# A change to a kernel

A Trainium2 kernel in raw Bass. Each change is traced through the code before it is run; then its result is given, and at the end why.

## The inputs

From the reference program:

~~~python
D_MODEL = 1024
BATCH = 1
SEQ = 256
DEPTH = 1
D_MIX = D_MODEL
D_LRU = D_MIX // 2
N_LRU_BLOCKS = 8
LRU_BLOCK = D_LRU // N_LRU_BLOCKS
CONV_WIDTH = 4
RG_C = 8.0
N_HEADS = 8
HEAD_DIM = (D_MIX - D_LRU) // N_HEADS
D_ATTN = N_HEADS * HEAD_DIM
ROT_DIM = HEAD_DIM // 4
ROPE_THETA = 500000.0
MOBA_BLOCK = 256
MOBA_TOPK = 3
Q_CHUNK = 8
MEM_LEN = 256
N_XHEADS = 4
XHEAD_DIM = D_MODEL // N_XHEADS
N_GROUPS = 4
EXPERTS_PER_GROUP = 8
N_EXPERTS = N_GROUPS * EXPERTS_PER_GROUP
EXPERT_TOPK = 2
D_FF_EXPERT = D_MODEL // 2
MOE_ROWS = 128
D_IN = 2 * D_LRU + 3 * D_ATTN
EPS = 1e-6
kernel_name = 'hymba_rglru_moba_hmoe_block'
~~~

The reference program's inputs, by name, type and shape:

~~~text
x: float32 [1, 256, 1024]
mem: float32 [1, 256, 1024]
norm_mix: float32 [1, 1024]
w_in: float32 [1, 1024, 2560]
conv_w: float32 [1, 4, 512]
conv_b: float32 [1, 512]
w_rg: float32 [1, 8, 64, 64]
b_rg: float32 [1, 512]
w_ig: float32 [1, 8, 64, 64]
b_ig: float32 [1, 512]
lru_lambda: float32 [1, 512]
norm_lru_out: float32 [1, 512]
norm_attn_out: float32 [1, 512]
w_out: float32 [1, 1024, 1024]
norm_cross: float32 [1, 1024]
norm_mem: float32 [1, 1024]
w_xq: float32 [1, 1024, 1024]
w_xkv: float32 [1, 1024, 2048]
w_xo: float32 [1, 1024, 1024]
norm_ffn: float32 [1, 1024]
w_router_group: float32 [1, 1024, 4]
b_router_group: float32 [1, 4]
w_router_expert: float32 [1, 1024, 32]
b_router_expert: float32 [1, 32]
w_gate_up: float32 [1, 32, 1024, 1024]
w_down: float32 [1, 32, 512, 1024]
norm_final: float32 [1024]
~~~

## The kernel

This version passes the check below. Parts that the changes do not touch are left out, as marked.

~~~python
from contextlib import ExitStack
import concourse.bass as bass
import numpy as np
from concourse import mybir
F32 = mybir.dt.float32
F32R = mybir.dt.float32r
I32 = mybir.dt.int32
ALU = mybir.AluOpType
ACT = mybir.ActivationFunctionType
AX = mybir.AxisListType
P = 128
D = 1024
S = 256
NH = S // P
KC = D // P
DL = 512
CT = DL // P
CONV = 4
HEADS = 8
HD = 64
HALF_ROT = 8
XH = 4
XHD = 256
GROUPS = 4
EXPERTS = 32
PER_GROUP = EXPERTS // GROUPS
FF = 512
EPS = 1e-6
UNIT = 4096
UNITS = 12
SLOTS = 32
BATCH = P // SLOTS
BATCHES = EXPERTS // BATCH
BIG = 1e30
GELU_IN = 0.7978845608028654
GELU_CUBE = 0.044715
EXPERT_UNITS = [(9, 10, 11), (6, 7, 8), (0, 1, 2), (3, 4, 5)]
STREAM = ["x_lru", "q", "k", "v", "g_lru", "xk0", "xk1", "out_lru", "out_attn", "xv0",
          "xq0", "xq1", "xv1", "xo0", "xo1"]
BY_COLUMNS = {"x_lru", "g_lru", "xk0", "xk1", "xq0", "xq1"}
HALVES = 2 * len(STREAM)
HALF = UNIT // 2
RAW = 4
UNIT_11_AT = 14
MIXER_DONE_AT = 24
SLOTS_W = 3
LAST_JOB = ["xl0", "xl1", None, "q1", None, "k1", None, "v1", "gl0", "gl1", "xk0", "xk1", "xk2", "xk3",
            "out1", "out5", "out3", "out7", None, "xv1", "xq0", "xq1", "xq2", "xq3", None, "xv3",
            None, "xo1", None, "xo3"]
PARAMS = {}
# ... lines 51 to 54 left out
N_PARAMS = sum(n for _, n in PARAMS.values())
N_ROUTES = GROUPS + EXPERTS
CONSTS = {}
# ... lines 58 to 60 left out
N_CONSTS = sum(n for _, n in CONSTS.values())
def constants():
    t = np.zeros((P, N_CONSTS), np.float32)
    def put(name, value):
        a, n = CONSTS[name]
        t[:, a:a + n] = value
# ... lines 67 to 79 left out
def lay_out_params(inputs):
    return np.concatenate([np.asarray(inputs[name]).reshape(n, P) for name, (_, n) in PARAMS.items()]).T
def lay_out_dense(inputs):
    def columns(name, a):
        return np.asarray(inputs[name])[0].reshape(KC, P, -1).transpose(1, 0, 2)[:, :, a:a + 512]
# ... lines 85 to 89 left out
        name, part = STREAM[m // 2], m % 2
# ... lines 91 to 99 left out
def lay_out_experts(inputs):
    gate_up = np.asarray(inputs["w_gate_up"])[0].reshape(EXPERTS, 2, CT, P, 2 * FF).transpose(0, 3, 1, 2, 4)
    down = np.asarray(inputs["w_down"])[0].reshape(EXPERTS, CT, P, 2, 512).transpose(0, 2, 3, 1, 4)
    return np.concatenate([gate_up.reshape(EXPERTS, P, 2 * UNIT), down.reshape(EXPERTS, P, UNIT)], axis=2)
def lay_out_late(inputs):
    router = np.concatenate([np.asarray(inputs["w_router_group"])[0], np.asarray(inputs["w_router_expert"])[0]], axis=1)
    bias = np.concatenate([np.asarray(inputs["b_router_group"]), np.asarray(inputs["b_router_expert"])], axis=1)
    blocks = np.zeros((P, 2, CT, P), np.float32)
    for n, name in enumerate(("w_rg", "w_ig")):
        w = np.asarray(inputs[name])[0]
        for b in range(w.shape[0]):
            r = HD * (b % 2)
            blocks[r:r + HD, n, b // 2, r:r + HD] = w[b]
    return np.concatenate([router.reshape(KC, P, N_ROUTES).transpose(1, 0, 2).reshape(P, -1),
                           np.broadcast_to(bias, (P, N_ROUTES)), blocks.reshape(P, -1)], axis=1)
JOBS = []
# ... lines 116 to 136 left out
BANKS = 8
OVER = 384
ACC_BANKS = (0, 1, 2, 3)
LATE = {"xo0": 6, "xo1": 7, "xo2": 4, "xo3": 5, "Tf0": 6, "Tf1": 7, "Tf2": 4, "Tf3": 5, "Tf4": 4,
        "route0": 6, "route1": 7, "rank0": 6, "rank1": 6, "over": 6}
BANK_OF, FILLS, FREED_BEFORE, FREED_AFTER = {}, {}, {}, {}
# ... lines 143 to 149 left out
READS_IN_A = list(_reads)
def block_kernel(nc, x, mem, dense, w_expert, norm_final, early, late, out):
    with ExitStack() as ctx:
        def sb(name, shape, dt=F32):
            return ctx.enter_context(nc.sbuf_tensor(name, shape, dt))[:]
        def sem(name):
            return ctx.enter_context(nc.semaphore(name))
        with (nc.sbuf_tensor("landing", [P, 2 * UNIT], F32) as landing,
              nc.sbuf_tensor("split_w", [P, 3 * UNIT], F32R) as split_w,
              nc.sbuf_tensor("split_act", [P, 2 * UNIT], F32R) as split_act,
              nc.sbuf_tensor("work", [P, 4 * UNIT], F32) as work):
# ... lines 161 to 166 left out
        xg = sb("xg", [P, KC, P])
# ... lines 168 to 170 left out
        take, gtake = (small[:, a:a + NH * P].rearrange("p (h e s) -> p h e s", h=NH, e=BATCH) for a in (0, 2 * P))
# ... lines 172 to 177 left out
        gates = sb("gates", [P, NH, EXPERTS])
# ... lines 179 to 182 left out
        psum = ctx.enter_context(nc.psum_tensor("psum", [P, BANKS, 512], F32))[:]
        def unit(u):
            return ring[:, u * UNIT:(u + 1) * UNIT]
        def scratch(u, off, n):
            return work[:, (u - 7) * UNIT + off:(u - 7) * UNIT + off + n]
        def spare(u, off, n):
            return ring[:, u * UNIT + off:u * UNIT + off + n]
        def const(name):
            a, n = CONSTS[name]
            return ctab[:, a:a + n]
        def param(name, c=None):
            a, n = PARAMS[name][0] + N_CONSTS, PARAMS[name][1]
            return ctab[:, a:a + n] if c is None else ctab[:, a + c:a + c + 1]
        def bank(b):
            return psum[:, b, :]
        def pb(job):
            return bank(BANK_OF[job])
        ident, ones, iota = const("ident"), const("ones"), const("iota")
        cos = const("cos").rearrange("p (h r) -> p h r", h=NH)
        sin = const("sin").rearrange("p (h r) -> p h r", h=NH)
        def tiles(ap, c=CT):
            return ap.rearrange("p (c t) -> p c t", c=c)
# ... lines 205 to 210 left out
        PAD = S + CONV - 1
# ... lines 212 to 234 left out
        def pair(src, off, c):
            return tuple(src[:, off + HALF * part:off + HALF * part + HALF].rearrange("p (c t) -> p c t", c=c)
                         for part in range(2))
        def slot(m, c):
            return pair(split_w, UNIT * (m % SLOTS_W), c)
# ... lines 240 to 245 left out
        def raw(m, c):
            return landing[:, HALF * (m % RAW):HALF * (m % RAW) + HALF].rearrange("p (c t) -> p c t", c=c)
        def chunks_of(m):
            return KC if STREAM[m // 2] in BY_COLUMNS else CT
        def rt(n, m=EXPERTS):
            return small[:, 256 + 64 * n:256 + 64 * n + NH * m].rearrange("p (h e) -> p h e", h=NH)
        logit = small[:, 640:712].rearrange("p (h e) -> p h e", h=NH)
# ... lines 253 to 255 left out
        def half_source(m):
            return dense[m].rearrange("p (c n) -> p c n", c=chunks_of(m))
# ... lines 258 to 269 left out
        dve_step, act_step, pool_step = sem("dve_step"), sem("act_step"), sem("pool_step")
# ... lines 271 to 287 left out
        slots_found, taken, gtaken = sem("slots_found"), sem("taken"), sem("gtaken")
        gathered, xg_ready = sem("gathered"), sem("xg_ready")
        turned, give_ready = sem("turned"), sem("give_ready")
# ... lines 291 to 313 left out
        SS, MS, RS = 0, 16, 32
        SUB, FINAL = 8, 12
        LATE_SS = SS + 8
        def expert_gu(j, part):
            return unit(EXPERT_UNITS[j][part]).rearrange("p (c n) -> p c n", c=CT)
        def expert_down(j):
            return unit(EXPERT_UNITS[j][2]).rearrange("p (s c n) -> p s c n", s=2, c=CT)
        def await_fill(eng, job):
            eng.wait_ge(filled[BANK_OF[job]], FILLS[job])
        def await_read(eng, job):
            eng.wait_ge(freed[BANK_OF[job]], FREED_AFTER[job])
        def await_first_read(eng, job):
            eng.wait_ge(freed[BANK_OF[job]], FREED_BEFORE[job] + 1)
        def await_split(eng, m):
            eng.wait_ge(w_lo, m + 1)
        def await_half_used(eng, m):
            if LAST_JOB[m]:
                await_fill(eng, LAST_JOB[m])
            else:
                eng.wait_ge(half_used, sum(j is None for j in LAST_JOB[:m + 1]))
        block = ctx.enter_context(nc.Block())
        @block.sync
        def _(sp):
            def load_expert(e, j, part, sides=range(2)):
                u = EXPERT_UNITS[j][part]
                for side in sides:
                    n = slice(HALF * side, HALF * side + HALF)
                    sp.dma_start(unit(u)[:, n], w_expert[e][:, UNIT * part:UNIT * part + UNIT][:, n]
                                 ).then_inc(loaded[u][side], 16)
            def load_part(e, j, part):
                u = EXPERT_UNITS[j][part]
                sp.dma_start(unit(u), w_expert[e][:, UNIT * part:UNIT * part + UNIT]).then_inc(loaded[u][1], 16)
            def load_unit(u, sides=range(2)):
                j = [u in units for units in EXPERT_UNITS].index(True)
                load_expert(j, j, EXPERT_UNITS[j].index(u), sides)
            def load_whole(e, j):
                u = EXPERT_UNITS[j][0]
                sp.dma_start(ring[:, u * UNIT:(u + 3) * UNIT], w_expert[e]).then_inc(whole_loaded[j], 16)
            def load_half(m):
                if m >= RAW:
                    await_split(sp, m - RAW)
                sp.dma_start(raw(m, chunks_of(m)), half_source(m)).then_inc(raw_loaded[m % RAW], 16)
# ... lines 356 to 400 left out
            for h in range(NH):
                await_read(sp, f"route{h}")
            sp.dma_start(gain_final, norm_final.partition_broadcast(P)).then_inc(gain_loaded, 16)
            def refill_gate_up(g, j, by_sides):
                for part in range(2):
                    sp.wait_ge(gu_used, 4 * BATCH * g + (4 * (j - BATCH) + 2 * part + 2))
                    if by_sides and part:
                        load_expert(BATCH * g + j, j, part)
                    else:
                        load_part(BATCH * g + j, j, part)
            def refill_down(g, j, by_sides):
                sp.wait_ge(y_done, 2 * BATCH * g + (2 * (j - BATCH) + 2))
                if by_sides:
                    load_expert(BATCH * g + j, j, 2)
                else:
                    load_part(BATCH * g + j, j, 2)
            def refill(g, last):
                for j in range(BATCH - 2 if last else BATCH):
                    refill_gate_up(g, j, False)
                    refill_down(g, j, False)
                if last:
                    refill_gate_up(g, BATCH - 2, False)
                    refill_gate_up(g, BATCH - 1, False)
                    refill_down(g, BATCH - 2, False)
                    refill_down(g, BATCH - 1, True)
# ... lines 426 to 430 left out
            refill(BATCHES - 1, True)
            await_read(sp, "over")
            over = sp.value_load(flag[0:1, 0:1])
            with sp.If(over > 0):
                sp.wait_ge(scattered, 2 * NH * BATCHES)
                with sp.Fori(0, EXPERTS) as e:
                    sp.wait_ge(ov_added, NH * e + 1)
# ... lines 438 to 443 left out
        def _(pe):
            mm, tr = nc.tensor.matmul, nc.tensor.transpose
            def begin(job):
                if FREED_BEFORE[job]:
                    pe.wait_ge(freed[BANK_OF[job]], FREED_BEFORE[job])
                return pb(job)
            def end(ins, job):
                ins.then_inc(filled[BANK_OF[job]], 1)
            def turn(prefix, src, cs=range(4)):
                for c in cs:
                    b = begin(f"{prefix}{c}")
                    for k in range(2):
                        for h in range(NH):
                            i = tr(b[:, 256 * k + P * h:256 * k + P * h + P],
                                   src[:, h, (2 * c + k) * P:(2 * c + k + 1) * P], ident)
                    end(i, f"{prefix}{c}")
# ... lines 460 to 473 left out
            def tokens_of(src, k, h):
                return src[:, k, h] if len(src.shape) == 4 else src[:, k, P * h:P * h + P]
# ... lines 476 to 490 left out
            def tokens_whole(m, jobs, src, turned=None):
                tokens(m, jobs, src, 0, last=False, turned=turned)
                tokens(m + 1, jobs, src, CT, first=False, turned=turned)
# ... lines 494 to 520 left out
            def score(n, tok, keys, out_ap):
                r = slice(HD * (n % 2), HD * (n % 2) + HD)
                return mm(out_ap, qkT[r, n // 2, tok], qkT[r, CT + n // 2, keys], start=True, stop=True)
# ... lines 524 to 608 left out
            for m in range(2):
                for c in range(2):
                    b = begin(f"Txp{2 * m + c}")
                    for k in range(2):
                        for h in range(NH):
                            i = tr(b[:, 256 * k + P * h:256 * k + P * h + P],
                                   xp[:, h, 2 * c + k, P * m:P * m + P], ident)
                    end(i, f"Txp{2 * m + c}")
            tokens(25, ["xv2", "xv3"], ms_, CT, first=False, halves=(1,))
            for c in range(4):
                await_read(pe, f"Txp{c}")
            for n in range(XH):
                for h in range(NH):
                    await_read(pe, f"xv{2 * (n // 2) + h}")
                b = begin(f"xpv{n}")
                for k in range(2):
                    for m in range(2):
                        i = mm(b[:, 256 * k:256 * k + 256], xv[:, m, XHD * n + P * k:XHD * n + P * k + P],
                               xpT[:, m, n, :], start=m == 0, stop=m == 1)
                end(i, f"xpv{n}")
            def open_sum(h, cb):
                b = ACC_BANKS[2 * h + cb]
                pe.wait_ge(freed[b], READS_IN_A[b])
                mm(bank(b), ident, res[:, h, 512 * cb:512 * cb + 512], start=True, stop=True, skip_group_check=True)
            def turn_late(job, h, ks):
                b = begin(job)
                for n, k in enumerate(ks):
                    i = tr(b[:, P * n:P * n + P], res[:, h, P * k:P * k + P], ident)
                end(i, job)
            def route(h, part):
                if part == 0:
                    begin(f"route{h}")
                for k in range(CT):
                    i = mm(pb(f"route{h}")[:, 0:N_ROUTES], xT[part][:, k, P * h:P * h + P],
                           router[:, CT * part + k, :], start=part == 0 and k == 0, stop=part == 1 and k == CT - 1)
                if part:
                    end(i, f"route{h}")
            tokens_whole(26, ["xo0", "xo1"], os_, "xpv")
            tokens(28, ["xo2", "xo3"], os_, 0, last=False, halves=(0,))
# ... lines 648 to 654 left out
            for c in (0, 1):
                await_read(pe, f"Tf{c}")
            route(0, 0)
            route(1, 0)
            await_read(pe, "Tf2")
            route(0, 1)
            tokens(28, ["xo2", "xo3"], os_, 0, last=False, halves=(1,))
            tokens(29, ["xo2", "xo3"], os_, CT, first=False, halves=(1,))
            picked = rt(4)
            pe.wait_ge(chosen, 1)
            end(mm(begin("rank0")[:, 0:EXPERTS], const("before"), picked[:, 0], start=True, stop=True), "rank0")
            open_sum(0, 0)
            await_read(pe, "xo3")
            turn_late("Tf3", 1, (4, 5))
            turn_late("Tf4", 1, (6, 7))
            open_sum(1, 0)
            for c in (3, 4):
                await_read(pe, f"Tf{c}")
            route(1, 1)
            begin("rank1")
            mm(pb("rank1")[:, 0:EXPERTS], ones, picked[:, 0], start=True, stop=False)
            GATHER, HY, GU = 4, 6, 7
            def gather_first(h, part, ks):
                for k in ks:
                    c = CT * part + k
                    i = mm(bank(GATHER + part)[:, P * k:P * k + P], res[:, h, P * c:P * c + P], ntake[:, h],
                           start=h == 0 and k == 0, stop=h == NH - 1, skip_group_check=True)
                if h and ks[-1] == CT - 1:
                    i.then_inc(gathered, 1)
            pe.wait_ge(first_taken, 1)
            for part in range(2):
                gather_first(0, part, range(CT))
            pe.wait_ge(chosen, 2)
            end(mm(pb("rank1")[:, 0:EXPERTS], const("before"), picked[:, 1], start=False, stop=True), "rank1")
            for h in range(NH):
                await_read(pe, f"route{h}")
                await_read(pe, f"rank{h}")
            picked_all = rt(4)
            begin("over")
            for h in range(NH):
                i = mm(pb("over")[:, OVER:OVER + EXPERTS], ones, picked_all[:, h], start=h == 0, stop=h == NH - 1)
            end(i, "over")
            def scatter(g, cb, halves):
                pe.wait_ge(y_act, 2 * BATCH * g + (2 * BATCH + cb - 1))
                pe.wait_ge(y_dve, 2 * BATCH * g + (2 * BATCH + cb - 1))
                for h in halves:
                    mm(bank(ACC_BANKS[2 * h + cb]), give[:, P * h:P * h + P], ybuf[:, 512 * cb:512 * cb + 512],
                       start=False, stop=True, skip_group_check=True).then_inc(scattered, 1)
            def turn_over(n):
                for _ in range(n):
                    mm(bank(GATHER + 1)[:, 0:P], ident, ident, start=True, stop=True, skip_group_check=True)
            def gather(part, ks):
                for k in ks:
                    for h in range(NH):
                        c = CT * part + k
                        i = mm(bank(GATHER + part)[:, P * k:P * k + P], res[:, h, P * c:P * c + P],
                               ntake[:, h], start=h == 0, stop=h == NH - 1)
                if ks[-1] == CT - 1:
                    i.then_inc(gathered, 1)
            def await_unit(g, j, part, passes):
                u = EXPERT_UNITS[j][part]
                if passes is None:
                    if part == 0:
                        pe.wait_ge(whole_loaded[j], 16 * g - 16)
                else:
                    if passes == 0:
                        pe.wait_ge(loaded[u][0], 16)
                    pe.wait_ge(loaded[u][1], 16 * passes + 16)
            def gate_up(g, j, passes, more=lambda: gather(1, range(2, CT))):
                half = bank(GU)[:, 256 * (j % 2):256 * (j % 2) + 256]
                for part in range(2):
                    if j == 0:
                        if part:
                            more()
                        pe.wait_ge(xg_ready, 2 * g + (1 + part))
                    w = expert_gu(j, part).rearrange("p c (two n) -> p c two n", two=2)
                    await_unit(g, j, part, passes)
                    for k in range(CT):
                        for strip in range(BATCH):
                            i = mm(half[SLOTS * strip:SLOTS * strip + SLOTS],
                                   xg[:, CT * part + k, SLOTS * j:SLOTS * j + SLOTS],
                                   w[:, k, :, P * strip:P * strip + P],
                                   start=part == 0 and k == 0, stop=part == 1 and k == CT - 1,
                                   tile_position=(0, SLOTS * strip))
                        if k % 2:
                            i.then_inc(gu_used, 1)
            def turn_gates(g):
                pe.wait_ge(gtaken, g + 1)
                for h in range(NH):
                    i = tr(bank(HY)[:, P * h:P * h + P], gtake[:, h].rearrange("p e s -> p (e s)"), ident)
                i.then_inc(turned, 1)
                pe.wait_ge(give_ready, g + 1)
            def await_y(n):
                pe.wait_ge(y_act, n)
                pe.wait_ge(y_dve, n)
            def turn_hidden(g, j):
                pe.wait_ge(hid_ready, BATCH * g + (j + 1))
                tr(bank(HY)[:, 256:256 + P], hid, ident).then_inc(hid_turned, 1)
            def down(g, j, side):
                w = expert_down(j)
                for k in range(CT):
                    for strip in range(BATCH):
                        i = mm(bank((HY, GATHER)[side])[SLOTS * strip:SLOTS * strip + SLOTS, 0:P],
                               hidTs[j % 2][:, SLOTS * k:SLOTS * k + SLOTS], w[:, side, k, P * strip:P * strip + P],
                               start=k == 0, stop=k == CT - 1, tile_position=(0, SLOTS * strip))
                i.then_inc(y_done, 1)
            def down_whole(g, j, passes):
                await_unit(g, j, 2, passes)
                for side in range(2):
                    down(g, j, side)
            def begin_group(g):
                pe.wait_ge(taken, g + 1)
                gather(0, range(CT))
                gather(1, range(2))
            def expert(g, j, passes):
                n = BATCH * g + (j + 1)
                gate_up(g, j, passes)
                finish_expert(g, j, passes)
            def finish_expert(g, j, passes):
                n = BATCH * g + (j + 1)
                if j:
                    await_y(2 * n - 2)
                else:
                    turn_gates(g)
                turn_hidden(g, j)
                pe.wait_ge(hidT_ready, n)
                down_whole(g, j, passes)
            def first_group():
                pe.wait_ge(taken, 1)
                gather_first(1, 0, range(CT))
                gather_first(1, 1, range(2))
                gate_up(0, 0, 0, lambda: gather_first(1, 1, range(2, CT)))
                pe.wait_ge(late_sumsq, 2 * NH)
                open_sum(0, 1)
                finish_expert(0, 0, 0)
                gate_up(0, 1, 0)
                open_sum(1, 1)
                finish_expert(0, 1, 0)
                for j in range(2, BATCH):
                    expert(0, j, 0)
                for cb in range(2):
                    scatter(0, cb, range(NH))
            def group(g, passes):
                begin_group(g)
                for j in range(BATCH):
                    expert(g, j, passes)
                for cb in range(2):
                    scatter(g, cb, range(NH))
            first_group()
            group(1, 1)
            with pe.Fori(2, BATCHES - 1) as g:
                group(g, None)
            g = BATCHES - 1
            begin_group(g)
            expert(g, 0, 2)
            expert(g, 1, 2)
            gate_up(g, 2, 2)
            await_y(2 * (EXPERTS - 2))
            turn_hidden(g, 2)
            gate_up(g, 3, 2)
            pe.wait_ge(hidT_ready, EXPERTS - 1)
            turn_hidden(g, 3)
            turn_over(4)
            pe.wait_ge(hidT_ready, EXPERTS)
            down_whole(g, 2, 2)
# ... lines 820 to 827 left out
            scatter(g, 1, range(NH))
            await_read(pe, "over")
            over = pe.value_load(flag[0:1, 0:1])
            with pe.If(over > 0):
                pe.wait_ge(ov_normed, 1)
                for half in range(2):
# ... lines 834 to 838 left out
                pe.wait_ge(ov_xT, 1)
                mm(bank(GATHER)[0:1, 0:1], ident[0:1, 0:1], ident[0:1, 0:1], start=True, stop=True).then_inc(ov_added, 1)
                with pe.Fori(0, EXPERTS) as e:
                    pe.wait_ge(ov_loaded, 16 * e + 16)
                    for h in range(NH):
                        n = NH * e + (h + 1)
                        for c in range(2):
                            for k in range(KC):
                                i = mm(bank(GATHER + c), ov_x[:, k, P * h:P * h + P],
                                       ov_gu_w[k // CT][:, k % CT, 512 * c:512 * c + 512], start=k == 0, stop=k == KC - 1)
                        i.then_inc(ov_gu, 1)
# ... lines 850 to 854 left out
                        for c in range(2):
                            for k in range(CT):
                                i = mm(bank(GATHER + c), ov_ht[:, P * k:P * k + P],
                                       ov_down_w[:, c, k, :], start=k == 0, stop=k == CT - 1)
                        i.then_inc(ov_y, 1)
# ... lines 860 to 865 left out
        def _(act):
            steps = [0]
            def link(ins):
                steps[0] += 1
                ins.then_inc(act_step, 1)
                act.wait_ge(act_step, steps[0])
            def copy(dst, src, scale=1.0, bias=0.0):
                return nc.scalar.activation(dst, src, ACT.Identity, scale=scale, bias=bias)
            def release(ins, job):
                ins.then_inc(freed[BANK_OF[job]], 1)
            def split_hi(m):
                act.wait_ge(raw_loaded[m % RAW], 16 * (m // RAW + 1))
                if m >= SLOTS_W:
                    await_half_used(act, m - SLOTS_W)
                copy(slot(m, chunks_of(m))[0], raw(m, chunks_of(m))).then_inc(w_hi, 1)
            def sum_squares(src, stage, halves=range(NH)):
                for h in halves:
                    col = SS + 2 * (stage - 1) + h
                    nc.scalar.activation(sq, src[:, h], ACT.Square, accum_out=stat[:, col:col + 1]
                                         ).then_inc(sumsq, 1)
                    act.wait_ge(sumsq, 2 * (stage - 1) + h + 1)
            def scale_half(stage, src, dst):
                act.wait_ge(rstd, stage)
                col = RS + 2 * (stage - 1) + 1
                copy(dst[:, 1], src[:, 1], stat[:, col:col + 1]).then_inc(normed_act, 1)
            def turned_hi(prefix, dst, gain, cs=range(4)):
                for c in cs:
                    await_fill(act, f"{prefix}{c}")
                    for k in range(2):
                        i = copy(dst[0][:, 2 * c + k], pb(f"{prefix}{c}")[:, 256 * k:256 * k + 256],
                                 param(gain, 2 * c + k))
                    release(i, f"{prefix}{c}")
            def plain(job, dst, c=2):
                await_fill(act, job)
                src = pb(job)
                if c == (2, NH):
                    src = src.rearrange("p (c h t) -> p c h t", c=2, h=NH)
                elif c:
                    src = src.rearrange("p (c t) -> p c t", c=c)
                release(copy(dst, src), job)
# ... lines 906 to 1026 left out
            def turned_tokens(c):
                await_fill(act, f"Tf{c}")
                for k in range(2):
                    i = copy(xT[c // 2][:, 2 * (c % 2) + k], pb(f"Tf{c}")[:, 256 * k:256 * k + 256],
                             param("norm_ffn", 2 * c + k))
                release(i, f"Tf{c}")
            def late_squares(h, cb):
                n = 2 * h + cb
                await_read(act, f"xo{2 * cb + h}")
                scratch_bank = ACC_BANKS[2 * h + 1]
                act.wait_ge(freed[scratch_bank], READS_IN_A[scratch_bank])
                nc.scalar.activation(bank(scratch_bank), res[:, h, 512 * cb:512 * cb + 512], ACT.Square,
                                     accum_out=stat[:, LATE_SS + n:LATE_SS + n + 1]).then_inc(late_sumsq, 1)
                act.wait_ge(late_sumsq, (1, 3, 2, 4)[n])
# ... lines 1041 to 1049 left out
            act.wait_ge(group_arg, 2)
            nc.scalar.activation(rt(9, GROUPS), rt(8, GROUPS), ACT.Exp).then_inc(group_exp, 1)
            act.wait_ge(chosen, 2)
            nc.scalar.activation(soft[:, 32:40], soft[:, 24:32], ACT.Exp).then_inc(expert_exp, 1)
            GATHER, HY, GU = 4, 6, 7
            def hidden(g, j):
                n = BATCH * g + (j + 1)
                act.wait_ge(gu_used, 4 * BATCH * g + 4 * (j + 1))
                nc.scalar.activation(th, bank(GU)[:, 256 * (j % 2):256 * (j % 2) + P], ACT.Tanh, scale=0.5
                                     ).then_inc(gu_tanh, 1)
                if j == 0:
                    act.wait_ge(turned, g + 1)
                    copy(give, bank(HY)[:, 0:S]).then_inc(give_ready, 1)
                act.wait_ge(hid_turned, n)
                copy(hidTs[j % 2], bank(HY)[:, 256:256 + P]).then_inc(hidT_ready, 1)
            def gather_y(g, j):
                for side in range(2):
                    act.wait_ge(y_done, 2 * BATCH * g + (2 * j + side + 1))
                    for strip in range(2):
                        r = slice(SLOTS * strip, SLOTS * strip + SLOTS)
                        at = 512 * side + P * strip
                        i = copy(ybuf[SLOTS * j:SLOTS * j + SLOTS, at:at + P], bank((HY, GATHER)[side])[r, 0:P])
                    i.then_inc(y_act, 1)
# ... lines 1073 to 1081 left out
            for j in (2, 3):
                gather_y(BATCHES - 1, j)
            await_read(act, "over")
            over = act.value_load(flag[0:1, 0:1])
            with act.If(over > 0):
# ... lines 1087 to 1094 left out
            for cb in range(2):
                for h in range(NH):
                    act.wait_ge(scattered, 2 * NH * (BATCHES - 1) + 2 * cb + h + 1)
                    col = SS + FINAL + 2 * cb + h
                    nc.scalar.activation(final_squares[:, 0:512], bank(ACC_BANKS[2 * h + cb]), ACT.Square,
# ... lines 1100 to 1112 left out
            def power(col, n, done):
                nc.gpsimd.tensor_tensor(stat[:, RS + col:RS + col + n], stat[:, MS + col:MS + col + n],
                                        const("power")[:, 0:n], ALU.pow).then_inc(done, 1)
# ... lines 1116 to 1152 left out
        def _(dve):
            steps = [0]
            V = nc.vector
            def link(ins):
                steps[0] += 1
                ins.then_inc(dve_step, 1)
                dve.wait_ge(dve_step, steps[0])
            def release(ins, job):
                ins.then_inc(freed[BANK_OF[job]], 1)
            def mean(col, n, width):
                return V.tensor_scalar(stat[:, MS + col:MS + col + n], stat[:, SS + col:SS + col + n],
                                       1.0 / width, EPS, ALU.mult, ALU.add)
            def split_lo(m):
                dve.wait_ge(w_hi, m + 1)
                hi, lo = slot(m, chunks_of(m))
                V.tensor_tensor(lo, raw(m, chunks_of(m)), hi.bitcast(F32), ALU.subtract).then_inc(w_lo, 1)
            def mean_squares(stage):
                dve.wait_ge(sumsq, 2 * stage)
                mean(2 * (stage - 1), 2, D).then_inc(meansq, 1)
            def scale_half(stage, src, dst):
                dve.wait_ge(rstd, stage)
                col = RS + 2 * (stage - 1)
                V.tensor_scalar(dst[:, 0], src[:, 0], stat[:, col:col + 1], None, ALU.mult).then_inc(normed_dve, 1)
            def rest(dst, src, gain, hi):
                return V.scalar_tensor_tensor(dst, src, gain, hi.bitcast(F32), ALU.mult, ALU.subtract)
            def turned_lo(prefix, dst, gain, cs=range(4)):
                for c in cs:
                    await_first_read(dve, f"{prefix}{c}")
                    for k in range(2):
                        t = 2 * c + k
                        i = rest(dst[1][:, t], pb(f"{prefix}{c}")[:, 256 * k:256 * k + 256], param(gain, t), dst[0][:, t])
                    release(i, f"{prefix}{c}")
            def plain(job, dst, c=2):
                await_fill(dve, job)
                src = pb(job).rearrange("p (c t) -> p c t", c=c) if c else pb(job)
                release(V.tensor_copy(dst, src), job)
# ... lines 1189 to 1216 left out
            link(V.tensor_scalar(lru[:, 0:4], param("b_rg"), 0.5, None, ALU.mult))
            V.tensor_scalar(lru[:, 4:8], param("b_ig"), 0.5, None, ALU.mult).then_inc(lru_params, 1)
            split_lo(3)
            plain("xl1", xlp[:, 2:4, CONV - 1:])
# ... lines 1221 to 1293 left out
            def normalize(h, p):
                dve.wait_ge(sexp, h + 1)
                link(V.reciprocal(soft[:, 16 + 8 * h:24 + 8 * h], soft[:, 16 + 8 * h:24 + 8 * h]))
                V.tensor_tensor(p, p, soft[:, 16 + 8 * h:24 + 8 * h].unsqueeze(2).to_broadcast([P, HEADS, P * (h + 1)]),
                                ALU.mult).then_inc(snorm, 1)
# ... lines 1299 to 1328 left out
            def add_out(cb, part):
                for h in range(NH):
                    job = f"out{4 * cb + 2 * part + h}"
                    await_fill(dve, job)
                    if part:
                        await_read(dve, f"out{4 * cb + h}")
                    o = res[:, h, 512 * cb:512 * cb + 512]
                    col = RS + SUB + 2 * part + h
                    release(V.scalar_tensor_tensor(o, pb(job), stat[:, col:col + 1], o, ALU.mult, ALU.add), job)
# ... lines 1338 to 1368 left out
            for h in range(NH):
# ... lines 1370 to 1372 left out
                link(V.reciprocal(r, r))
                V.tensor_tensor(xp[:, h], xp[:, h], r.unsqueeze(2).to_broadcast([P, XH, S]), ALU.mult).then_inc(xnorm, 1)
            for c in (1, 3):
                plain(f"Txp{c}", xpT[:, c // 2, 2:4])
# ... lines 1377 to 1384 left out
            def add_xo(job, cb, h):
                await_fill(dve, job)
                o = res[:, h, 512 * cb:512 * cb + 512]
                release(V.tensor_tensor(o, pb(job), o, ALU.add), job)
            def late_tokens(job, k, n, h):
                await_fill(dve, job)
                release(V.tensor_tensor(xT[1][:, k - CT:k - CT + n, P * h:P * h + P],
                                        pb(job)[:, 0:P * n].rearrange("p (c t) -> p c t", c=n),
                                        param("norm_ffn")[:, k:k + n].unsqueeze(2).to_broadcast([P, n, P]), ALU.mult), job)
            def late_mean(h):
                ss, ms = LATE_SS + 2 * h, MS + 6 + h
                dve.wait_ge(late_sumsq, 3 + h)
                link(V.tensor_scalar(stat[:, ms:ms + 1], stat[:, ss:ss + 1], 1.0 / D, EPS, ALU.mult, ALU.add))
                V.scalar_tensor_tensor(stat[:, ms:ms + 1], stat[:, ss + 1:ss + 2], 1.0 / D, stat[:, ms:ms + 1],
                                       ALU.mult, ALU.add).then_inc(meansq, 1)
            def take_logits(h):
                dve.wait_ge(rstd, 4 + h)
                await_fill(dve, f"route{h}")
                release(V.scalar_tensor_tensor(logit[:, h], pb(f"route{h}")[:, 0:N_ROUTES],
                                               stat[:, RS + 6 + h:RS + 7 + h], route_bias, ALU.mult, ALU.add), f"route{h}")
                await_read(dve, f"route{h}")
            V.memset(rankm_more[:, :, EXPERTS:], -1.0)
            add_xo("xo0", 0, 0)
# ... lines 1408 to 1416 left out
            def by_group(ap):
                return ap.rearrange("p h (g e) -> p h g e", g=GROUPS)
            def numbers(col):
                return soft[:, col:col + NH * GROUPS].rearrange("p (h g) -> p h g", h=NH)
            def spread(ap, like):
                return ap.unsqueeze(len(like.shape) - 1).to_broadcast(list(like.shape))
            def first_of_max(*searches):
                def operate(stage, src, best, cand, index, pick):
                    flat = cand if len(cand.shape) == 3 else cand.rearrange("p h g e -> p h (g e)")
                    if stage == 0:
                        return V.tensor_reduce(best, src, AX.X, ALU.max)
                    if stage == 1:
                        return V.tensor_tensor(cand, src, spread(best, src), ALU.is_equal)
                    if stage == 2:
                        places = iota[:, 0:flat.shape[-1]].unsqueeze(1).to_broadcast(list(flat.shape))
                        return V.scalar_tensor_tensor(flat, flat, -64.0, places, ALU.mult, ALU.add)
                    if stage == 3:
                        return V.tensor_reduce(index, cand, AX.X, ALU.min)
                    return V.tensor_tensor(pick, cand, spread(index, src), ALU.is_equal)
# ... lines 1436 to 1443 left out
            g_best, g_index, g_sum = soft[:, 48:50], soft[:, 50:52], soft[:, 52:54]
            g_pick, g_cand, g_logit = rt(10, GROUPS), rt(11, GROUPS), logit[:, :, 0:GROUPS]
            best1, best2, index, less, e21, gate1 = (numbers(col) for col in (0, 8, 16, 24, 32, 40))
            cand, pick1, pick2, picked, rest = (by_group(rt(n)) for n in range(1, 6))
            e_logit = logit[:, :, GROUPS:]
            def choose(h):
                t = slice(h, h + 1)
                take_logits(h)
                first_of_max((by_group(e_logit[:, t]), best1[:, t], cand[:, t], index[:, t], pick1[:, t]),
                             (g_logit[:, t], g_best[:, t], g_cand[:, t], g_index[:, t], g_pick[:, t]))
                V.tensor_tensor(rt(8, GROUPS)[:, t], g_logit[:, t], spread(g_best[:, t], g_logit[:, t]), ALU.subtract
                                ).then_inc(group_arg, 1)
                link(V.scalar_tensor_tensor(rt(5)[:, t], rt(2)[:, t], -BIG, e_logit[:, t], ALU.mult, ALU.add))
                first_of_max((rest[:, t], best2[:, t], cand[:, t], index[:, t], pick2[:, t]))
                V.tensor_tensor(less[:, t], best2[:, t], best1[:, t], ALU.subtract)
                link(V.tensor_tensor(picked[:, t], pick1[:, t], pick2[:, t], ALU.add))
                V.tensor_tensor(picked[:, t], picked[:, t], spread(g_pick[:, t], picked[:, t]), ALU.mult).then_inc(chosen, 1)
                dve.wait_ge(chosen, h + 1)
            def place(h):
                await_fill(dve, f"rank{h}")
                release(V.scalar_tensor_tensor(rankm[:, h], pb(f"rank{h}")[:, 0:EXPERTS], 1.0, rt(4)[:, h],
                                               ALU.add, ALU.mult), f"rank{h}")
                await_read(dve, f"rank{h}")
            shape = [P, BATCH, SLOTS]
            def find_slots(h, first):
                return V.tensor_tensor(take[:, h], rankm_more[:, h, bass.ds(first, BATCH)].unsqueeze(2).to_broadcast(shape),
                                       iota[:, 1:SLOTS + 1].unsqueeze(1).to_broadcast(shape), ALU.is_equal)
            def slots_times_rstd(h):
                return V.tensor_scalar(ntake[:, h], take[:, h].rearrange("p e s -> p (e s)"),
                                       stat[:, RS + 6 + h:RS + 7 + h], None, ALU.mult)
            def take_slots(first, n):
                for h in range(NH):
                    i = find_slots(h, first)
                i.then_inc(slots_found, 1)
                dve.wait_ge(slots_found, n)
                for h in range(NH):
                    i = slots_times_rstd(h)
                i.then_inc(taken, 1)
            def first_slots(h):
                for e in range(BATCH):
                    i = V.tensor_scalar(ntake[:, h, SLOTS * e:SLOTS * e + SLOTS], iota[:, 1:SLOTS + 1],
                                        rankm[:, h, e:e + 1], stat[:, RS + 6 + h:RS + 7 + h], ALU.is_equal, ALU.mult)
                return i
            choose(0)
            add_xo("xo3", 1, 1)
            late_tokens("Tf4", 6, 2, 1)
            late_mean(1)
            place(0)
            first_slots(0).then_inc(first_taken, 1)
            find_slots(0, 0)
            choose(1)
            place(1)
            first_slots(1).then_inc(taken, 1)
            find_slots(1, 0).then_inc(slots_found, 1)
            dve.wait_ge(group_exp, 1)
            link(V.tensor_reduce(g_sum, rt(9, GROUPS), AX.X, ALU.add))
            dve.wait_ge(expert_exp, 1)
            link(V.scalar_tensor_tensor(gate1, e21, 1.0, spread(g_sum, gate1), ALU.add, ALU.mult))
            link(V.reciprocal(gate1, gate1))
            link(V.tensor_tensor(gate1, gate1, g_pick, ALU.mult))
            link(V.tensor_tensor(e21, e21, gate1, ALU.mult))
            V.tensor_tensor(pick1, pick1, spread(gate1, pick1), ALU.mult)
            link(V.tensor_tensor(pick2, pick2, spread(e21, pick2), ALU.mult))
            link(V.tensor_tensor(by_group(gates), pick1, pick2, ALU.add))
            await_fill(dve, "over")
            link(V.tensor_reduce(soft[:, 0:1], pb("over")[:, OVER:OVER + EXPERTS], AX.X, ALU.max))
            link(V.tensor_scalar(soft[:, 0:1], soft[:, 0:1], SLOTS + 0.5, None, ALU.is_ge))
            release(V.tensor_copy(flag, soft[:, 0:1]), "over")
            await_read(dve, "over")
            def gates_and_gather(g):
                dve.wait_ge(slots_found, g + 1)
                dve.wait_ge(taken, g + 1)
                for h in range(NH):
                    i = V.tensor_tensor(gtake[:, h], take[:, h],
                                        gates[:, h, bass.ds(BATCH * g, BATCH)].unsqueeze(2).to_broadcast(shape), ALU.mult)
                i.then_inc(gtaken, 1)
                for part in range(2):
                    dve.wait_ge(gathered, 2 * g + (1 + part))
                    V.tensor_tensor(xg[:, CT * part:CT * part + CT], bank(4 + part).rearrange("p (c n) -> p c n", c=CT),
                                    param("norm_ffn")[:, CT * part:CT * part + CT].unsqueeze(2).to_broadcast([P, CT, P]),
                                    ALU.mult).then_inc(xg_ready, 1)
                dve.wait_ge(gtaken, g + 1)
            def hidden(g, j):
                n = BATCH * g + (j + 1)
                half = bank(7)[:, 256 * (j % 2):256 * (j % 2) + 256]
                dve.wait_ge(gu_tanh, n)
                V.scalar_tensor_tensor(th, th, 1.0, half[:, 0:P], ALU.add, ALU.mult).then_inc(gu_half, 1)
                dve.wait_ge(gu_half, n)
                V.scalar_tensor_tensor(hid, th, 0.5, half[:, P:2 * P], ALU.mult, ALU.mult).then_inc(hid_ready, 1)
            def gather_y(g, j):
                for side in range(2):
                    dve.wait_ge(y_done, 2 * BATCH * g + (2 * j + side + 1))
                    for strip in range(2, 4):
                        r = slice(SLOTS * strip, SLOTS * strip + SLOTS)
                        at = 512 * side + P * strip
                        i = V.tensor_copy(ybuf[SLOTS * j:SLOTS * j + SLOTS, at:at + P], bank((6, 4)[side])[r, 0:P])
                    i.then_inc(y_dve, 1)
            with dve.Fori(0, BATCHES - 1) as g:
                gates_and_gather(g)
                take_slots(BATCH * g + BATCH, g + 2)
                for j in range(BATCH):
                    hidden(g, j)
                    gather_y(g, j)
            gates_and_gather(BATCHES - 1)
            for j in range(2):
                hidden(BATCHES - 1, j)
                gather_y(BATCHES - 1, j)
            for j in (2, 3):
                hidden(BATCHES - 1, j)
            for j in (2, 3):
                gather_y(BATCHES - 1, j)
            many = dve.value_load(flag[0:1, 0:1])
            with dve.If(many > 0):
                dve.wait_ge(scattered, 2 * NH * BATCHES)
                for h in range(NH):
                    i = V.tensor_scalar(res[:, h], res[:, h], stat[:, RS + 6 + h:RS + 7 + h], None, ALU.mult)
                i.then_inc(ov_normed, 1)
                V.tensor_scalar(ov_gates, rankm, float(SLOTS + 1), None, ALU.is_ge).then_inc(ov_gate, 1)
                dve.wait_ge(ov_gate, 1)
                V.tensor_tensor(ov_gates, ov_gates, gates, ALU.mult).then_inc(ov_gate, 1)
                dve.wait_ge(ov_gate, 2)
                dve.wait_ge(ov_turned, 1)
                for k in range(KC):
                    i = V.tensor_scalar(ov_x[:, k], bank(4 + k // 2)[:, 256 * (k % 2):256 * (k % 2) + 256],
                                        param("norm_ffn", k), None, ALU.mult)
                i.then_inc(ov_xT, 1)
                with dve.Fori(0, EXPERTS) as e:
                    for h in range(NH):
                        n = NH * e + (h + 1)
# ... lines 1573 to 1575 left out
                        V.scalar_tensor_tensor(ov_h, ov_th, 0.5, bank(5), ALU.mult, ALU.mult).then_inc(ov_hid, 1)
                        V.tensor_copy(ov_g, ov_gates[:, h, bass.ds(e, 1)]).then_inc(ov_gate, 1)
                        dve.wait_ge(ov_gate, n + 2)
                        dve.wait_ge(ov_y, n)
# ... lines 1580 to 1583 left out
            def times_gain(h, cb):
                n = slice(512 * cb, 512 * cb + 512)
                return V.tensor_tensor(fin[:, h, n], bank(ACC_BANKS[2 * h + cb]), gain_final[:, n], ALU.mult)
# ... lines 1587 to 1601 left out
def kernel(**inputs):
    import concourse.bacc as bacc
    from concourse.bass_utils import run_bass_kernel_spmd
    nc = bacc.Bacc("TRN2", target_bir_lowering=False, num_devices=1, dynamic_dma_scratch_size=1024)
# ... lines 1606 to 1611 left out
    args = [nc.dram_tensor(name, a.shape, F32, kind="ExternalInput").ap() for name, a in arrays.items()]
    args.append(nc.dram_tensor("out_0", (1, S, D), F32, kind="ExternalOutput").ap())
# ... lines 1614 to 1617 left out
~~~

## The check

Each version is built for the chip and then run in the instruction-level simulator with its race detector on. The run must end, and the outputs must be finite and agree with the reference within bounds. A version can fail by a data race, a semaphore race, a deadlock, NaN or inf, wrong values, a read of memory that it has not written, or a refusal by the build. The simulator fills memory that was never written with NaN and refuses most reads of bytes that still belong to an earlier tile.

## Change 1, to the kernel above

~~~diff
--- before.py
+++ after.py
@@ -686,14 +686,14 @@
                 gather_first(0, part, range(CT))
             pe.wait_ge(chosen, 2)
             end(mm(pb("rank1")[:, 0:EXPERTS], const("before"), picked[:, 1], start=False, stop=True), "rank1")
-            for h in range(NH):
-                await_read(pe, f"route{h}")
-                await_read(pe, f"rank{h}")
-            picked_all = rt(4)
-            begin("over")
-            for h in range(NH):
-                i = mm(pb("over")[:, OVER:OVER + EXPERTS], ones, picked_all[:, h], start=h == 0, stop=h == NH - 1)
-            end(i, "over")
+            def count_all():
+                for h in range(NH):
+                    await_read(pe, f"route{h}")
+                    await_read(pe, f"rank{h}")
+                begin("over")
+                for h in range(NH):
+                    i = mm(pb("over")[:, OVER:OVER + EXPERTS], ones, picked[:, h], start=h == 0, stop=h == NH - 1)
+                end(i, "over")
             def scatter(g, cb, halves):
                 pe.wait_ge(y_act, 2 * BATCH * g + (2 * BATCH + cb - 1))
                 pe.wait_ge(y_dve, 2 * BATCH * g + (2 * BATCH + cb - 1))
@@ -783,7 +783,10 @@
                 pe.wait_ge(taken, 1)
                 gather_first(1, 0, range(CT))
                 gather_first(1, 1, range(2))
+                for h in range(NH):
+                    await_read(pe, f"route{h}")
                 gate_up(0, 0, 0, lambda: gather_first(1, 1, range(2, CT)))
+                count_all()
                 pe.wait_ge(late_sumsq, 2 * NH)
                 open_sum(0, 1)
                 finish_expert(0, 0, 0)
@@ -1495,6 +1498,22 @@
             place(1)
             first_slots(1).then_inc(taken, 1)
             find_slots(1, 0).then_inc(slots_found, 1)
+            def give_gates(g):
+                for h in range(NH):
+                    i = V.tensor_tensor(gtake[:, h], take[:, h],
+                                        gates[:, h, bass.ds(BATCH * g, BATCH)].unsqueeze(2).to_broadcast(shape), ALU.mult)
+                i.then_inc(gtaken, 1)
+            def take_gathered(g, part):
+                dve.wait_ge(gathered, 2 * g + (1 + part))
+                V.tensor_tensor(xg[:, CT * part:CT * part + CT], bank(4 + part).rearrange("p (c n) -> p c n", c=CT),
+                                param("norm_ffn")[:, CT * part:CT * part + CT].unsqueeze(2).to_broadcast([P, CT, P]),
+                                ALU.mult).then_inc(xg_ready, 1)
+            def gates_and_gather(g):
+                dve.wait_ge(taken, g + 1)
+                give_gates(g)
+                for part in range(2):
+                    take_gathered(g, part)
+                dve.wait_ge(gtaken, g + 1)
             dve.wait_ge(group_exp, 1)
             link(V.tensor_reduce(g_sum, rt(9, GROUPS), AX.X, ALU.add))
             dve.wait_ge(expert_exp, 1)
@@ -1503,26 +1522,18 @@
             link(V.tensor_tensor(gate1, gate1, g_pick, ALU.mult))
             link(V.tensor_tensor(e21, e21, gate1, ALU.mult))
             V.tensor_tensor(pick1, pick1, spread(gate1, pick1), ALU.mult)
+            take_gathered(0, 0)
             link(V.tensor_tensor(pick2, pick2, spread(e21, pick2), ALU.mult))
             link(V.tensor_tensor(by_group(gates), pick1, pick2, ALU.add))
+            dve.wait_ge(slots_found, 1)
+            give_gates(0)
+            take_gathered(0, 1)
+            dve.wait_ge(gtaken, 1)
             await_fill(dve, "over")
             link(V.tensor_reduce(soft[:, 0:1], pb("over")[:, OVER:OVER + EXPERTS], AX.X, ALU.max))
             link(V.tensor_scalar(soft[:, 0:1], soft[:, 0:1], SLOTS + 0.5, None, ALU.is_ge))
             release(V.tensor_copy(flag, soft[:, 0:1]), "over")
             await_read(dve, "over")
-            def gates_and_gather(g):
-                dve.wait_ge(slots_found, g + 1)
-                dve.wait_ge(taken, g + 1)
-                for h in range(NH):
-                    i = V.tensor_tensor(gtake[:, h], take[:, h],
-                                        gates[:, h, bass.ds(BATCH * g, BATCH)].unsqueeze(2).to_broadcast(shape), ALU.mult)
-                i.then_inc(gtaken, 1)
-                for part in range(2):
-                    dve.wait_ge(gathered, 2 * g + (1 + part))
-                    V.tensor_tensor(xg[:, CT * part:CT * part + CT], bank(4 + part).rearrange("p (c n) -> p c n", c=CT),
-                                    param("norm_ffn")[:, CT * part:CT * part + CT].unsqueeze(2).to_broadcast([P, CT, P]),
-                                    ALU.mult).then_inc(xg_ready, 1)
-                dve.wait_ge(gtaken, g + 1)
             def hidden(g, j):
                 n = BATCH * g + (j + 1)
                 half = bank(7)[:, 256 * (j % 2):256 * (j % 2) + 256]
@@ -1538,7 +1549,11 @@
                         at = 512 * side + P * strip
                         i = V.tensor_copy(ybuf[SLOTS * j:SLOTS * j + SLOTS, at:at + P], bank((6, 4)[side])[r, 0:P])
                     i.then_inc(y_dve, 1)
-            with dve.Fori(0, BATCHES - 1) as g:
+            take_slots(BATCH, 2)
+            for j in range(BATCH):
+                hidden(0, j)
+                gather_y(0, j)
+            with dve.Fori(1, BATCHES - 1) as g:
                 gates_and_gather(g)
                 take_slots(BATCH * g + BATCH, g + 2)
                 for j in range(BATCH):
~~~

### Trace

1. The diff, hunk by hunk.
 - PE, hunk 1: the "over" count (bank 6, columns 384 to 415) becomes `count_all()`, with its `route`/`rank` read waits. `picked_all` becomes `picked`.
 - PE, hunk 2: `first_group` gains `await_read(pe, f"route{h}")` before `gate_up(0, 0, ...)` and calls `count_all()` after it.
 - DVE, hunk 3: `give_gates`, `take_gathered` and a new `gates_and_gather` without the `slots_found` wait.
 - DVE, hunk 4: `take_gathered(0, 0)`, `give_gates(0)` and `take_gathered(0, 1)` move before `await_fill(dve, "over")`. Buffers: `gtake`, `take`, `xg`, banks 4 and 5; semaphores `gathered`, `xg_ready`, `gtaken`.
 - DVE, hunk 5: group 0 is peeled, and the loop becomes `Fori(1, BATCHES - 1)`.

2. Names in hunk 1. PE already has `picked = rt(4)`, the same view as the old `picked_all`. The `small` ranges are: `take` 0:256, `gtake` 256:512, `rt(4)` 512:576, logits 640:712. Could `give_gates(0)`, now earlier, destroy `picked` before the count reads it? No: `gtake` stops at 512. It does cover `rt(1)` to `rt(3)`, which hold `cand`, `pick1` and `pick2`. Their last use is `link(V.tensor_tensor(by_group(gates), pick1, pick2, ALU.add))`, and `link` waits for its completion before `give_gates(0)`. That closes the overlay.

3. Does gating the first `gate_up` still protect bank 7? The removed position waited for `route0`, `route1`, `rank0` and `rank1` reads before anything in `first_group`. `route1` occupies bank 7, and `GU = 7`. The new loop waits for both route reads immediately before `gate_up(0, 0, ...)`. The rank jobs occupy bank 6, which `gate_up` does not touch; `count_all` waits for their reads before writing bank 6. Both places are covered.

4. Is there a deadlock in the new order? PE fills `rank1`, and DVE's `place(1)` and `first_slots(1).then_inc(taken, 1)` follow. PE passes `taken >= 1`, and `gather_first(1, 0, range(CT))` makes `gathered` 1. DVE has not needed "over" yet; `take_gathered(0, 0)` makes `xg_ready` 1.
 PE runs part 0 of the gate/up product, then `more()`, which makes `gathered` 2. DVE has meanwhile formed `gates` and run `give_gates(0)` (`gtaken` 1), and `take_gathered(0, 1)` makes `xg_ready` 2. The ACT inputs are `group_exp` after `group_arg >= 2` and `expert_exp` after `chosen >= 2`, both already produced by DVE. PE finishes part 1 and issues the count; DVE then passes `await_fill(dve, "over")`. No cycle appears.

5. Group 0's DVE waits. `dve.wait_ge(slots_found, 1)` precedes `give_gates(0)`; that increment is on `find_slots(1, 0)`, the later of the two DVE slot searches. The group 0 reads of `take` end before `dve.wait_ge(gtaken, 1)`, so `take_slots(BATCH, 2)` may overwrite it. `ntake` is rewritten only after `gathered >= 2`, attached to the final PE gather.
 For g = 1 the dropped wait is met inside `take_slots(4, 2)` by `dve.wait_ge(slots_found, n)`, n = 2. For g = 6 the loop's prior trip called `take_slots(24, 7)`, and it calls `take_slots(28, 8)` itself. The last `gates_and_gather(7)` finds `taken` 8. The counts are whole.

6. What did the old position of `gtaken` order? Formerly DVE ran `await_fill(dve, "over")`, then a linked `tensor_reduce` of `pb("over")[:, OVER:OVER + EXPERTS]`, then `release` and `await_read`, and only afterwards `gates_and_gather(0)`, which raised `gtaken` to 1. PE's `turn_gates(0)` begins with `pe.wait_ge(gtaken, g + 1)`. That wait therefore also held PE until DVE had left bank 6.
 In the new order `gtaken` is 1 before DVE even waits for "over". Does any other PE wait replace the lost edge?

7. The PE sequence after the count: `end(i, "over")`; `pe.wait_ge(late_sumsq, 2 * NH)`; `open_sum(0, 1)`, which waits on an accumulator bank's `freed`; `finish_expert(0, 0, 0)`; `turn_gates(0)`; `tr(bank(HY)[:, P * h:P * h + P], ...)` for h = 0, 1, with `HY = 6`.
 `late_sumsq` comes from ACT square sums, and accumulator banks are 0 to 3. Neither follows DVE's read of "over". `await_read` of "over" appears on PE only after the last scatter. `hid_ready` does follow the DVE read, but it is waited on in `turn_hidden`, after both gate transposes.

8. So PE writes bank 6, columns 0 to 255, all four quadrants, while DVE may be reading columns 384 to 415 of bank 6 on the same partitions. The columns are disjoint. Is this enough? The Trainium skill's PSUM page says a collision is by bank and quadrant, not address, and that disjoint columns of one bank still collide between TensorE writes and VectorE reads. Nothing orders the pair.
 ACT's `copy(give, bank(HY)[:, 0:S])` waits on `turned`, which has the same missing edge, so it too is unordered with the DVE reduction.

9. How close in time are the two? DVE usually sits at `await_fill` when the count finishes and reads only 32 columns, while PE first runs the 512-column `open_sum(0, 1)`. The accesses may often miss each other. That is timing, not an order: DVE can be late, since its `gtaken` wait and earlier work carry no bound against PE. The code elsewhere treats bank 6 by bank: `await_y(2 * n - 2)` precedes `turn_hidden`, which writes columns 256 to 383 while the y reads take columns 0 to 127.

10. Remaining places. `down` into bank 6 follows `hid_ready`, hence the DVE read. DVE's `take_gathered(0, 0)` reads bank 4 while PE writes bank 5 in `more()`; the banks differ. The has_written bits cleared by the transposes do not alter "over" data, so no wrong value follows from that. Placement of `th` and `hid` is in omitted lines and is not guessed at. New vector operands are the same forms as the removed ones.

11. Weighing. Values, names, counts and progress close. The one fault is the lost edge from the "over" read to the gate transposes in bank 6, a PSUM bank conflict between PE and DVE with no ordering wait. The forecast is that the race detector reports it. The remaining doubt is whether it reports unordered accesses with disjoint columns when they do not meet in time.

Verdict before the run: it fails with a data race (chance of passing: 27 in 100).

### Result

The version failed with a data race.

~~~text
PsumBankConflict: PSUM bank conflict (core 0): DVE READ(psum) and the earlier PE WRITE(psum) both use PSUM bank 6, partitions 0-31, and nothing orders them: the earlier instruction is PE instruction #1278 and engine DVE is only synchronized with PE instructions through #1275.
Prior Instruction I-1793 :  PE Matmult out=[dt.float32@psum_set+3200:[[4096, 128], [1, 128]]] in=[dt.float32@ctab_set:[[781, 128], [1, 128]], dt.float32@small_set+384:[[1152, 128], [1, 128]]] start_tensor_calc=True stop_tensor_calc=True is_transpose=True tile_size=(128, 128) tile_position=(0, 0)  update:S[turned]++1
Current Instruction I-4187 : DVE TensorReduce wait:S[filled6]>=15 out=[dt.float32@soft_set:[[64, 128], [1, 1]]] in=[dt.float32@psum_set+3456:[[4096, 128], [1, 32]]] op=AluOpType.max axis=AxisListType.X  update:S[dve_step]++1
~~~

## Trying a fix

Steps 6 to 8 found this. PE #1278 is the `h = 1` gate transpose, bank 6 columns 128 to 255; DVE I-4187 is the "over" reduction, whose `filled6>=15` reaches only #1275. PE needs the "over" read wait before `finish_expert(0, 0, 0)`, after the count and `open_sum(0, 1)`.

~~~diff
--- before.py
+++ after.py
@@ -790,4 +790,5 @@
                 pe.wait_ge(late_sumsq, 2 * NH)
                 open_sum(0, 1)
+                await_read(pe, "over")
                 finish_expert(0, 0, 0)
                 gate_up(0, 1, 0)
~~~

The wait holds both gate transposes until DVE's copy to `flag` releases bank 6, and ACT's `give` copy follows through `turned`. DVE reaches that release with only the already issued count and gathers from PE, so no cycle forms. No counter changes. The earlier count and gate/up work keep their place. What remains is a second conflict hidden by the first, likely only through the omitted placement of `th`. Chance of passing: 90 in 100.

The patched version passed the check.

The run confirms the added wait and reports no second conflict; the patched version was not run on a chip. The patch cures the fault: it orders PE's gate transposes, and through `turned` ACT's `give` copy, after DVE's read of "over". It gives up only the overlap of those accesses with the DVE work from that read through `release`; the moved count and DVE work stay. The forecast's doubt about `th` rested on left-out lines, and nothing came of it in this check.

## Why change 1 failed

The deciding rule is in the message, and the Trainium skill's PSUM page agrees: PSUM is guarded by bank and quadrant, not by address, so two engines that access one bank and quadrant at the same time collide even at disjoint columns.

Before the change DVE read "over" first and raised `gtaken` only afterwards, so `pe.wait_ge(gtaken, g + 1)` in `turn_gates(0)` also held PE until DVE had left bank 6. On a chip an overlap raises `PSUM_COLLISION` and can give the reader wrong data; whether these two would overlap there is not run.

The trace in hindsight. The forecast was right, by the real cause. Steps 6 to 8 decided it: the lost `gtaken` edge, no replacement wait on PE, and collision by bank.

Step 9 is false in "its `gtaken` wait and earlier work carry no bound against PE". PE waits for `xg_ready` 2 before part 1 and the count, and for `gtaken` 1 before the transposes, so all DVE work up to `gtaken` is bounded. Only the reduction through `release` is loose. Its "usually sits at `await_fill`" is a guess; the message lists the transpose as the earlier access.

The result settles step 11's doubt in part: disjoint columns are reported, on the ground that nothing orders the two; the message does not say whether they met in time.

Step 10 is false in "while PE writes bank 5 in `more()`": `gate_up` waits for `xg_ready` 1, which `take_gathered(0, 0)` raises, before part 0 and so before `more()`. The bank 5 writes that can run beside that read are those of `gather_first(1, 1, range(2))`; the banks still differ, so its conclusion stands.

To carry over. When a PSUM access moves to the other side of a semaphore increment, list the other engines' accesses, reads and writes alike, to the same bank and quadrant that relied on that increment, and check that another wait orders them, even when the columns are disjoint.
